# A change to a kernel

A Trainium2 kernel in Tile. Each change is traced through the code before it is run; then its result is given, and at the end why.

## The inputs

From the reference program:

~~~python
D_MODEL = 2048
BATCH = 1
SEQ = 256
DEPTH = 2
N_MIXERS = 3
ROPE_THETA = 500000.0
ROPE_FRACTION = 4
Q_BLOCK = 128
NORM_EPS = 1e-6
ADA_CHUNKS = 6
FFN_HIDDEN = -(-8 * D_MODEL // (3 * 256)) * 256
DA_HEADS = D_MODEL // 128
DA_QK_DIM = 64
DA_V_DIM = 2 * DA_QK_DIM
DA_Q_COLS = DA_HEADS * 2 * DA_QK_DIM
DA_IN = 2 * DA_Q_COLS + DA_HEADS * DA_V_DIM
SSD_INNER = 2 * D_MODEL
SSD_HEAD_DIM = 64
SSD_HEADS = SSD_INNER // SSD_HEAD_DIM
SSD_GROUPS = 8
SSD_HPG = SSD_HEADS // SSD_GROUPS
SSD_STATE = 128
SSD_CONV = 4
SSD_CHUNK = 128
SSD_CONV_DIM = SSD_INNER + 2 * SSD_GROUPS * SSD_STATE
SSD_IN = SSD_INNER + SSD_CONV_DIM + SSD_HEADS
SA_HEADS = D_MODEL // 128
SA_KV_HEADS = 4
SA_HEAD_DIM = 128
SA_REP = SA_HEADS // SA_KV_HEADS
IDX_HEADS = 16
IDX_DIM = 64
TOPK_MAX = 256
SA_IN = SA_HEADS * SA_HEAD_DIM + 2 * SA_KV_HEADS * SA_HEAD_DIM + IDX_HEADS * IDX_DIM + IDX_DIM + IDX_HEADS
kernel_name = 'hybrid_diffattn_ssd_dsa_block'
~~~

The reference program's inputs, by name, type and shape:

~~~text
x: float32 [1, 256, 2048]
c: float32 [1, 2048]
positions: int32 [1, 256]
norm1_g: float32 [2, 2048]
norm2_g: float32 [2, 2048]
ada_w: float32 [2, 2048, 12288]
ada_b: float32 [2, 12288]
ffn_w_gate_up: float32 [2, 2048, 11264]
ffn_w_down: float32 [2, 5632, 2048]
da_w_in: float32 [1, 2048, 6144]
da_w_out: float32 [1, 2048, 2048]
da_q_norm_g: float32 [1, 64]
da_k_norm_g: float32 [1, 64]
da_lambda_q1: float32 [1, 64]
da_lambda_k1: float32 [1, 64]
da_lambda_q2: float32 [1, 64]
da_lambda_k2: float32 [1, 64]
da_subln_g: float32 [1, 128]
ssd_w_in: float32 [1, 2048, 10304]
ssd_conv_w: float32 [1, 4, 6144]
ssd_conv_b: float32 [1, 6144]
ssd_dt_bias: float32 [1, 64]
ssd_a_log: float32 [1, 64]
ssd_d_skip: float32 [1, 64]
ssd_norm_g: float32 [1, 4096]
ssd_w_out: float32 [1, 4096, 2048]
sa_w_in: float32 [0, 2048, 4176]
sa_w_out: float32 [0, 2048, 2048]
sa_q_norm_g: float32 [0, 128]
sa_k_norm_g: float32 [0, 128]
sa_idx_k_norm_g: float32 [0, 64]
~~~

## The kernel

This version passes the check below. Parts that the changes do not touch are left out, as marked.

~~~python
import math
from collections import deque
from contextlib import ExitStack
import concourse.bass as bass
import concourse.tile as tile
from concourse import mybir
from concourse.bass_isa import ReduceOp
from concourse.masks import make_identity
from concourse._compat import with_exitstack
F32 = mybir.dt.float32
F32R = mybir.dt.float32r
BF16 = mybir.dt.bfloat16
I32 = mybir.dt.int32
AF = mybir.ActivationFunctionType
ALU = mybir.AluOpType
AX = mybir.AxisListType
PSUM = bass.MemoryType.PSUM
D = 2048
T = 256
F = 5632
EPS = 1e-6
NEG = -1.0e30
INV_FREQ = [1.0, 0.1939227432012558, 0.03760603070259094, 0.007292664609849453,
            0.0014142135623842478, 0.00027424818836152554, 5.3182957344688475e-05,
            1.0313385246263351e-05]
LAMBDA_INIT = 0.8 - 0.6 * math.exp(-0.3 * 0)
RAW_BUFS = 7
W_BUFS = 4
RIPE = 1
PACE = 4
EPI = 3
ADA_UNITS = 140
PIECES = {
    "da_w_in": [(c, 512) for c in range(0, 6144, 512)],
    "da_w_out": [(c, 512) for c in range(0, 2048, 512)],
    "ffn_w_gate_up": [(c, 512) for c in range(0, 11264, 512)],
    "ffn_w_down": [(c, 512) for c in range(0, 2048, 512)],
    "ssd_w_in": [(c, 512) for c in range(0, 8704, 512)] + [(8704, 384), (9088, 384), (9472, 384), (9856, 448)],
    "ssd_w_out": [(c, 512) for c in range(0, 2048, 512)],
}
GRANULES = [(0, 256), (256, 256), (512, 512), (1024, 512), (1536, 512)]
LAG = 2
class Laid:
    def __init__(self, ap, name, rows, layer=0):
        self.ap, self.pieces = ap, PIECES[name]
        self.at, n = {}, 0
        for col, w in self.pieces:
            self.at[col] = n, w
            n += w
        self.width = n
        self.base = layer * rows * n
    def unit(self, row, col, n):
        at, w = self.at[col]
        assert w == n and row % 256 == 0
        return bass.AP(tensor=self.ap.tensor, offset=self.ap.offset + self.base + row * self.width + 256 * at,
                       ap=[[2 * n, 128], [1, 2 * n]])
def lay(w, name):
    import numpy as np
    parts = []
    for m in w:
        blocks = [m[:, c:c + n].reshape(-1, 2, 128, n).transpose(0, 2, 1, 3).reshape(m.shape[0] // 256, -1)
                  for c, n in PIECES[name]]
        parts.append(np.concatenate(blocks, axis=1).reshape(-1))
    return np.ascontiguousarray(np.concatenate(parts)[None, :])
def lay_mods(w):
    import numpy as np
    parts = []
    for v, kt, n in ((0, 4, 256), (1, 4, 256), (2, 8, 128)):
        for f in range(v * D, v * D + D, n):
            parts.append(w[:, f:f + n].reshape(16 // kt, kt, 128, n).transpose(0, 2, 1, 3).reshape(-1))
    return np.ascontiguousarray(np.concatenate(parts)[None, :])
def two_pi_parts():
    r = 2.0 * math.pi
    c1 = math.floor(r * 512.0) / 512.0
    r -= c1
    c2 = math.floor(r * 2.0 ** 21) / 2.0 ** 21
    r -= c2
    c3 = math.floor(r * 2.0 ** 33) / 2.0 ** 33
    return c1, c2, c3, r - c3
@with_exitstack
def block_kernel(ctx: ExitStack, tc: tile.TileContext, x, c, positions, norm1_g, norm2_g, ada_w, ada_b,
# ... lines 82 to 92 left out
        def __init__(self, engine, key, cost):
            self.engine, self.key, self.cost = engine, key, cost
        def __getattr__(self, name):
            fn = getattr(self.engine, name)
            def issue(dst, *a, **k):
                load[self.key] += self.cost(dst, a, k)
                return fn(dst, *a, **k)
            return issue
    def columns(ap):
        n = 1
        for d in ap.shape[1:]:
            n *= d
        return n
    pe = Metered(pe, "pe", lambda d, a, k: columns(d) * (0.42 if a and a[0].dtype == F32R else 0.84) + 3)
    dve = Metered(dve, "dve", lambda d, a, k: columns(d) * 1.04 + 65)
    const = ctx.enter_context(tc.tile_pool(name="const", bufs=1))
    rawp = ctx.enter_context(tc.tile_pool(name="rawp", bufs=RAW_BUFS))
    wp = ctx.enter_context(tc.tile_pool(name="wp", bufs=W_BUFS))
    actp = ctx.enter_context(tc.tile_pool(name="actp", bufs=4))
    rowp = ctx.enter_context(tc.tile_pool(name="rowp", bufs=1))
    t2 = ctx.enter_context(tc.tile_pool(name="t2", bufs=4))
    sm = ctx.enter_context(tc.tile_pool(name="sm", bufs=16))
    psum = ctx.enter_context(tc.tile_pool(name="psum", bufs=4, space=PSUM))
    ctx.enter_context(tc.manual_schedule())
    def bank(tag):
        return psum.tile([128, 512], F32, tag=tag, name=tag, bufs={"mm": 4, "wk": 3, "po": 1}[tag])
    def tmp(name="tmp"):
        return t2.tile([128, 512], F32, tag="t2", name=name)
    def small(n, name="sm"):
        return sm.tile([128, 8], F32, tag="sm", name=name)[:, :n]
    def small128(name):
        return t2.tile([128, 512], F32, tag="t2", name=name)[:, :128]
    def bcast(ap1, n):
        return bass.AP(tensor=ap1.tensor, offset=ap1.offset, ap=[[0, 128], [1, n]])
    fifo = deque()
    lagging = []
    waiting = {"u": 0}
# ... lines 130 to 134 left out
    def take(what, n=1):
        while free[what] < n:
            yield
        free[what] -= n
    def give(what, n=1):
        free[what] += n
    active = []
    pending = deque()
    def start(gen):
        if next(gen, StopIteration) is not StopIteration:
            active.append(gen)
        return gen
    gap = {"n": 0}
    hurry = []
    def step_all():
        for g in list(active):
            if next(g, StopIteration) is StopIteration:
                active.remove(g)
        gap["n"] -= 1
        if pending and gap["n"] <= 0 and pending[0][0]():
            _, g, n = pending.popleft()
            gap["n"] = n
            if next(g, StopIteration) is not StopIteration:
                active.append(g)
    def room():
        if not ada.get("metered"):
            return True
        if max(load["dve"] + 1200.0 * len(ripe), load["dma"]) > load["pe"] + ada["metered"]:
            return False
        return True
# ... lines 165 to 183 left out
    def flush_jobs(left=0):
        while len(jobs) > left:
            jobs.popleft()()
            while ripe:
                ripe.popleft()[1]()
        while ripe:
            ripe.popleft()[1]()
    def flush_steps():
        while active or pending:
            step_all()
    def step_until(gen):
        while gen in active:
            step_all()
    def pop():
        kind, fn = fifo.popleft()
        if kind == "c":
            fn()
            return
        if waiting["u"] <= 1:
            low_parts()
        done = fn()
        waiting[kind] -= 1 if done is None else done
        if kind == "u":
            tick()
    def flush():
        low_parts()
        while fifo:
            pop()
    def call(fn):
        fifo.append(("c", fn))
    def split_unit(w, row, col, n, p=wp):
        raw = rawp.tile([128, 2, 512], F32, tag="raw", name="raw")
        load["dma"] += 1270.0
        sp.dma_start(raw.rearrange("p a n -> p (a n)")[:, :2 * n], w.unit(row, col, n))
        raw = raw.rearrange("p a n -> p (a n)")[:, :2 * n].rearrange("p (a n) -> p a n", n=n)
        wh = p.tile([128, 2, 512], F32R, tag="wh", name="wh", bufs=W_BUFS)
        wl = p.tile([128, 2, 512], F32R, tag="wl", name="wl", bufs=W_BUFS)
        act.copy(wh[:, :, :n], raw)
        low_parts()
        lagging.append(lambda: dve.tensor_tensor(wl[:, :, :n], raw, wh[:, :, :n].bitcast(F32),
                                                 op=ALU.subtract))
        return wh, wl
    def low_parts():
        while lagging:
            lagging.pop(0)()
    def push_unit(w, row, col, n, mm):
        while waiting["u"] >= limit["u"]:
            pop()
        u = split_unit(w, row, col, n)
        waiting["u"] += 1
        fifo.append(("u", lambda: mm(u)))
    def load_raw(ap):
        raw = rawp.tile([128, 2, 512], F32, tag="raw", name="raw").rearrange("p a n -> p (a n)")
        sp.dma_start(raw, ap)
        return raw
    def push_raw(ap, fn):
        while len(stream) > 3:
            stream.popleft()[1]()
        raw = load_raw(ap)
        stream.append([LAG, lambda: fn(raw)])
    def products(ps, hl, half, w, n, first, last):
        h, l = hl
        wh, wl = w
        for a in range(2):
            k = 2 * half + a
            pe.matmul(ps[:, :n], h[:, k, :], wh[:, a, :n], start=first and a == 0, stop=False)
            pe.matmul(ps[:, :n], h[:, k, :], wl[:, a, :n], start=False, stop=False)
            pe.matmul(ps[:, :n], l[:, k, :], wh[:, a, :n], start=False, stop=last and a == 1)
    def feature_products(bk, hl, half, w, n, first, last):
        h, l = hl
        wh, wl = w
        for a in range(2):
            k = 2 * half + a
            for v, m in ((wh, h), (wh, l), (wl, h)):
                for f in range(n // 128):
                    o = (f % 2) * 256
                    pe.matmul(bk()[f // 2][:, o:o + 256], v[:, a, f * 128:(f + 1) * 128],
                              m[:, k, :], start=first and a == 0 and v is wh and m is h and f % 2 == 0,
                              stop=last and a == 1 and v is wl, skip_group_check=True)
    class Banks:
        def __init__(self, tags=("mm", "mm")):
            self.tags = tags
            self.b = None
        def __call__(self):
            if self.b is None:
                self.b = [bank(t) for t in self.tags]
            return self.b
    tail = []
    def push_features(bk, hq, w, row, col, n, first, last):
        def run(u, half):
            feature_products(bk, hq(), half, u, n, first and half == 0, last and half == 1)
        for half in range(2):
            push_unit(w, row + half * 256, col, n, lambda u, half=half: run(u, half))
    def push_k4(bk, hq, w, row, col, n, first, last, keep=False, between=None):
        def run(u, half):
            def block(b):
                products(bk()[b], hq()[b], half, u, n, first and half == 0, last and half == 1)
            if keep:
                tail.append(block)
                return 0
            for b in range(2):
                block(b)
                if hurry and b == 0:
                    step_all()
            return 1
# ... lines 289 to 294 left out
    def act_tiles():
        return (actp.tile([128, 4, 256], F32R, tag="ah", name="ah"),
                actp.tile([128, 4, 256], F32R, tag="al", name="al"))
    def blocks(hl):
        return [tuple(t[:, :, b * 128:(b + 1) * 128] for t in hl) for b in range(2)]
    def split_act(parts):
        h, l = act_tiles()
        for at, src in parts:
            act.copy(at(h), src)
            dve.tensor_tensor(at(l), src, at(h).bitcast(F32), op=ALU.subtract)
        return blocks((h, l))
    ident = const.tile([128, 128], F32, name="ident")
    make_identity(nc, ident)
    class Columns:
        def __init__(self, groups, st, queue):
            self.groups = groups
            self.st = st
            for i, (_, aps) in enumerate(groups):
                r = 0
                for a in aps:
                    queue.dma_start(self.st[r:r + a.shape[0], i, :], a)
                    r += a.shape[0]
        def finish(self, i):
            t = self.groups[i][0]
            n = t.shape[1]
            ps = bank("wk")
            pe.transpose(ps[:, :n], self.st[:n, i, :], ident[:n, :n])
            dve.tensor_copy(t, ps[:, :n])
    gcols = const.tile([128, 65], F32, name="gcols")
    bias_cols = [const.tile([128, 64], F32, name=f"bias{l}") for l in range(2)]
    bias_rows = ada_b.rearrange("l (v k p) -> l v k p", v=6, p=128)
    crows = rowp.tile([16, 128], F32, tag="acc", name="crows", bufs=2)
    sp.dma_start(crows, c.rearrange("o (k p) -> (o k) p", p=128))
    cols0 = Columns([
# ... lines 329 to 332 left out
                    actp.tile([128, 8, 128], F32, tag="ah", name="stage"), act)
    xt = [const.tile([128, D], F32, name=f"x_{b}") for b in range(2)]
    xq = [[xt[b][:, q * 512:(q + 1) * 512] for q in range(4)] for b in range(2)]
    ones = const.tile([128, 1], F32, name="ones")
    pool.memset(ones, 1.0)
    neghalf = const.tile([128, 16], F32, name="neghalf")
# ... lines 339 to 342 left out
    subc = const.tile([128, 1], F32, name="subc")
    def rstd_of(ss, n, count, name, out=None):
        v = small(n, name) if out is None else out
        pool.tensor_scalar(v, ss, 1.0 / count, EPS, op0=ALU.mult, op1=ALU.add)
        pool.tensor_tensor(v, v, neghalf[:, :n], op=ALU.pow)
        return v
    ssq = [[const.tile([128, 4], F32, name=f"ssq_{l}_{b}") for b in range(2)] for l in range(2)]
    def square_sum(src, dst):
        j = tmp("junk")
        act.activation(j, src, AF.Square, accum_out=dst)
    mods = {}
    def ada_job(layer, vec, finish, gate=False):
        st = {}
        last = 16 if gate else 15
        def unit(hf, k):
            def run():
                col = vec * D + hf * 1024
                raw = rawp.tile([128, 2, 512], F32, tag="raw", name="raw")
# ... lines 361 to 366 left out
                def use():
                    if k == 0:
                        st["acc"] = rowp.tile([128, 1024], F32, tag="acc", name="acc", bufs=2)
                        dve.tensor_scalar(st["acc"], rv, cT[:, 0:1], None, op0=ALU.mult)
                    else:
                        acc = st["acc"]
                        dve.scalar_tensor_tensor(acc, rv, 1.0 / 128.0 if k == 16 else cT[:, k:k + 1], acc,
                                                 op0=ALU.mult, op1=ALU.add)
                    if k == last:
                        acc = st["acc"]
                        ripe.append([1, lambda: finish(acc, hf)])
                ripe.append([RIPE, use])
# ... lines 379 to 383 left out
    def to_cols(acc, finish, hf):
        def steps():
            if ada.get("by_pool"):
                row = rowp.tile([128, D], F32, tag="gate", name="row")
# ... lines 388 to 390 left out
                pool.dma_start(sums[hf].rearrange("k p -> (k p)")[None, :], row[0:1, 0:1024])
                t = tmp("sums")[:8, :128]
                pool.dma_start(t, sums[hf])
                for _ in range(10):
                    yield
                yield from take("wk")
                ps = bank("wk")
                pe.transpose(ps[:, :8], t, ident[:8, :8])
                yield
                finish(ps[:, :8])
                give("wk")
                return
            yield from take("wk")
            ps = bank("wk")
            for k in range(8):
                pe.matmul(ps[:, k:k + 1], acc[:, k * 128:(k + 1) * 128], ones, start=True, stop=True)
# ... lines 407 to 410 left out
    def fin_shift(key, bias):
        t = mods["T", key] = const.tile([128, 16], F32, name=f"sh{key}")
        def f(acc, hf):
            sl = slice(8 * hf, 8 * hf + 8)
            to_cols(acc, lambda ps: dve.tensor_tensor(t[:, sl], ps, bias[:, sl], op=ALU.add), hf)
        return f
    def fin_scale(key, bias, g):
        t = mods["S", key] = const.tile([128, 16], F32, name=f"sc{key}")
        def f(acc, hf):
            sl = slice(8 * hf, 8 * hf + 8)
            def finish(ps):
                dve.tensor_tensor(t[:, sl], ps, bias[:, sl], op=ALU.add)
                dve.scalar_tensor_tensor(t[:, sl], t[:, sl], 1.0, g[:, sl], op0=ALU.add, op1=ALU.mult)
            to_cols(acc, finish, hf)
        return f
    def fin_gate(key):
        def f(acc, hf):
            if hf == 0:
                mods["G", key] = rowp.tile([128, D], F32, tag="gate", name="gate")
            for i in range(2):
                o = hf * 1024 + i * 512
                pool.partition_all_reduce(mods["G", key][:, o:o + 512], acc[:, i * 512:(i + 1) * 512], 128,
                                          ReduceOp.add)
        return f
    class Norm:
        def __init__(self, par, S, Tm):
            self.par, self.S, self.Tm = par, S, Tm
            self.ps, self.r = {}, {}
            self.h, self.whole = {}, {}
        def rstd(self, b):
            s = small(1, "ssum")
            dve.tensor_reduce(s, ssq[self.par][b], axis=AX.X, op=ALU.add)
            self.r[b] = rstd_of(s, 1, D, "rstd")
        def scaled(self, b, q, on_dve=False):
            xn = tmp("xn")
            if on_dve:
                dve.tensor_scalar(xn, xq[b][q], self.r[b], None, op0=ALU.mult)
            else:
                act.mul(xn, xq[b][q], self.r[b])
            return xn
        def transposes(self, b, q, xn, tag="wk"):
            ps = bank(tag)
            for i in range(4):
                pe.transpose(ps[:, i * 128:(i + 1) * 128], xn[:, i * 128:(i + 1) * 128], ident)
            self.ps[b, q] = ps
        def finish(self, b, q, on_act=False, later=False):
            ps = self.ps.pop((b, q))
            hm = tmp("hm")
            if q not in self.whole:
                self.whole[q] = act_tiles()
# ... lines 461 to 472 left out
            for a in range(2):
                k2 = slice(2 * a, 2 * a + 2)
                act.copy(h[:, k2, :], hm3[:, k2, :])
            def low():
                for a in range(2):
                    k2 = slice(2 * a, 2 * a + 2)
                    dve.tensor_tensor(l[:, k2, :], hm3[:, k2, :], h[:, k2, :].bitcast(F32), op=ALU.subtract)
# ... lines 480 to 482 left out
        def push_q(self, q, w, col, n, bk, features=False, between=None):
            if features:
                push_features(bk, lambda: self.whole[q], w, q * 512, col, n, q == 0, q == 3)
            else:
                push_k4(bk, lambda: self.h[q], w, q * 512, col, n, q == 0, q == 3, between=between)
        def push(self, w, col, n, bk, features=False, after=None):
            for q in range(4):
                self.push_q(q, w, col, n, bk, features)
                if after and q == 1:
                    call(after)
    def ahead_unit(end, i):
        w, col, n = end["next"]
        end.setdefault("xs", []).append(split_unit(w, i * 256, col, n, end["xp"]))
    def cross(end, norm, w, col, n, bk, leave):
        resid, xs = end["resid"], end["xs"]
        def first(b, q, halves=(0, 1)):
            for i in halves:
                products(bk()[b], norm.h[q][b], i, xs[2 * q + i], n, q == 0 and i == 0, False)
# ... lines 501 to 514 left out
        low = norm.finish(0, 1, True, True)
# ... lines 516 to 520 left out
        def scale():
            xn[0] = norm.scaled(1, 0, True)
            xn[1] = norm.scaled(1, 1)
# ... lines 524 to 531 left out
        low = norm.finish(1, 1, True, True)
# ... lines 533 to 550 left out
    def residual(ps, b, ch, gate, par, final=False):
        t = tmp("res")
        dve.tensor_tensor(t, ps, gate[:, ch * 512:(ch + 1) * 512], op=ALU.mult)
        dve.tensor_tensor(xq[b][ch], xq[b][ch], t, op=ALU.add)
        if final:
            q = sp if ch == 3 else pool
            q.dma_start(out[0, b * 128:(b + 1) * 128, ch * 512:(ch + 1) * 512], xq[b][ch])
        else:
            square_sum(xq[b][ch], ssq[par][b][:, ch:ch + 1])
    def residuals(bk, ch, key, par, final=False, blocks=(0, 1)):
        for b in blocks:
            residual(bk()[b], b, ch, mods["G", key], par, final)
    ph = ExitStack()
    dc = ph.enter_context(tc.tile_pool(name="dc", bufs=1))
    op_ = ph.enter_context(tc.tile_pool(name="op", bufs=8))
    pha = ExitStack()
    dp = pha.enter_context(tc.tile_pool(name="dp", bufs=1))
    for b in range(2):
        sp.dma_start(xt[b], x[0, b * 128:(b + 1) * 128, :])
    wide = rowp.tile([128, D], F32, tag="gate", name="junk")
    rx = []
    def row_scale(b):
        s = small(1, "ssum")
        act.activation(wide, xt[b], AF.Square, accum_out=s)
        rx.append(rstd_of(s, 1, D, "rstd"))
    row_scale(0)
    ps = bank("wk")
    pe.transpose(ps[:, :16], crows, ident[:16, :16])
    cT = const.tile([128, 16], F32, name="cT")
    act.activation(cT, ps[:, :16], AF.Silu)
    cT32 = dp.tile([128, 512], F32, name="cT32").rearrange("p (k m) -> p k m", m=32)
    dve.tensor_copy(cT32, cT[:, :, None].to_broadcast([128, 16, 32]))
    row_scale(1)
    c32m = dp.tile([128, 128], F32, name="c32m")
    pool.memset(c32m, 1.0 / 32.0)
    gate0 = mods["G", "m0"] = rowp.tile([128, D], F32, tag="gate", name="gate")
    posi = dc.tile([128, 2], I32, name="posi")
    pool.dma_start(posi, positions.rearrange("o (b t) -> t (o b)", t=128))
    gbs, gcol = {}, {}
    for nm, g in (("q", q_g), ("k", k_g)):
        gbs[nm] = dc.tile([128, 16], F32, name=f"gb{nm}")
        pool.dma_start(gbs[nm], bcast(g[0], 16))
        gcol[nm] = dc.tile([128, 1], F32, name=f"gc{nm}")
        for cc in range(2):
            pool.dma_start(gcol[nm][64 * cc:64 * cc + 64, :], g[0].rearrange("(d o) -> d o", o=1))
    lv = dp.tile([128, 512], F32, tag="on", name="lv", bufs=1)[:, :256].rearrange("p (i d) -> p i d", d=64)
    for i, v in enumerate((lq1, lk1, lq2, lk2)):
        pool.dma_start(lv[:, i, :], bcast(v[0], 64))
    ls = dc.tile([128, 2], F32, name="ls")
    def rotary_tables():
        posf = dc.tile([128, 2], F32, name="posf")
        dve.tensor_copy(posf, posi)
        ang = dc.tile([128, 2, 8], F32, name="ang")
# ... lines 604 to 611 left out
        for name, off in (("sin", 0.0), ("cos", 0.25)):
            t = dc.tile([128, 2, 8], F32, name=name)
            kk = dc.tile([128, 2, 8], F32, name=name + "k")
            kh = dc.tile([128, 2, 8], F32, name=name + "h")
# ... lines 616 to 641 left out
        for nm, sc in (("q", 0.125), ("k", 1.0)):
            gb, gc = gbs[nm], gcol[nm]
            A = dc.tile([128, 2, 16], F32, name=f"A{nm}")
            Bt = dc.tile([128, 2, 16], F32, name=f"B{nm}")
# ... lines 646 to 659 left out
    nlam = dc.tile([128, 1], F32, name="nlam")
    negm = []
    for qb in range(2):
        m = dc.tile([128, 512], BF16, name=f"negm{qb}")
# ... lines 664 to 669 left out
    identb = dc.tile([128, 128], BF16, name="identb")
    dve.tensor_copy(identb, ident)
    S0 = const.tile([128, 16], F32, name="S0")
    T0 = const.tile([128, 16], F32, name="T0")
    xT = [dp.tile([128, 4, 256], F32, tag=t, name=f"x{t}", bufs=2) for t in ("qT", "qT", "kT", "kT")]
    whole, hq = {}, {}
    def turn_x(q, b):
        xn = tmp("xn")
        dve.tensor_scalar(xn, xq[b][q], rx[b], None, op0=ALU.mult)
        ps = bank("wk")
        for i in range(4):
            pe.transpose(ps[:, i * 128:(i + 1) * 128], xn[:, i * 128:(i + 1) * 128], ident)
        act.copy(xT[q][:, :, b * 128:(b + 1) * 128], ps.rearrange("p (k t) -> p k t", k=4))
    def modulate(gi):
        f, n = GRANULES[gi]
        hms = []
        for k in range(f // 128, (f + n) // 128, 2):
            q, half = k // 4, k % 4 // 2
            if q not in whole:
                whole[q] = act_tiles()
                hq[q] = blocks(whole[q])
            hm = tmp("hm").rearrange("p (k t) -> p k t", k=2)
            hms.append((k // 2, whole[q], slice(2 * half, 2 * half + 2), hm))
            for i in range(2):
# ... lines 694 to 696 left out
        for _, (h, l), k2, hm in hms:
            act.copy(h[:, k2, :], hm)
        yield
        for at, (h, l), k2, hm in hms:
# ... lines 701 to 703 left out
    def item(vec, f, u):
        at = ((vec * 8 + f // 256) * 4 + u) * 131072
        return bass.AP(tensor=ada_m.tensor, offset=ada_m.offset + at, ap=[[1024, 128], [1, 1024]])
    def sums_of(vec, f, n, tag):
        st, items = {}, []
        def use(raw, sub, u):
            if sub == 0 and u == 0:
                st["ps"] = bank(tag)
            o = sub * 256
            for a in range(4):
                k = 4 * u + a
                pe.matmul(st["ps"][32 * a:32 * a + 32, o:o + 256], cT32[:, k, :], raw[:, a * 256:(a + 1) * 256],
                          start=(u == 0), stop=(u == 3), tile_position=(0, 32 * a), skip_group_check=True)
            if u == 3 and o + 256 == n:
                st["sb"] = tmp("adasb")
                act.copy(st["sb"][:, :n], st["ps"][:, :n])
        for sub in range(n // 256):
            for u in range(4):
                items.append((item(vec, f + 256 * sub, u), lambda raw, sub=sub, u=u: use(raw, sub, u)))
        return st, items
    def granule(gi):
        f, n = GRANULES[gi]
# ... lines 726 to 728 left out
        for vec in range(2):
            st, items = sums_of(vec, f, n, ("po", "wk")[vec])
            def finish(vec=vec, st=st):
                ps2 = bank("wk")
                for i in range(nk):
                    pe.matmul(ps2[:, i:i + 1], st["sb"][:, i * 128:(i + 1) * 128], c32m[:, 0:1], start=True, stop=True)
                t = S0 if vec else T0
                dve.tensor_tensor(t[:, sl], ps2[:, :nk], b_cols[0, vec][:, sl], op=ALU.add)
                if vec:
                    dve.scalar_tensor_tensor(t[:, sl], t[:, sl], 1.0, n1c[0][:, sl], op0=ALU.add, op1=ALU.mult)
                    active.append(modulate(gi))
# ... lines 740 to 742 left out
    def gate_load():
        c = gate["next"]
        if c < 16 and not gate["raws"]:
            gate["next"] += 1
            for u in range(2):
                at = (64 + 2 * c + u) * 131072
                gate["raws"].append(load_raw(bass.AP(tensor=ada_m.tensor, offset=ada_m.offset + at,
                                                     ap=[[1024, 128], [1, 1024]])))
    def gate_sum():
# ... lines 752 to 754 left out
        c = gate["next"] - 1
        ps = bank("mm")
        for u, raw in enumerate(raws):
            for a in range(8):
# ... lines 759 to 761 left out
        sb = small128("gsum")
        act.copy(sb, ps[:, 0:128])
        def steps():
            yield
            pe.matmul(ps[:, 128:256], c32m, sb, start=True, stop=True, skip_group_check=True)
            yield
            o = slice(c * 128, c * 128 + 128)
            dve.tensor_tensor(gate0[:, o], gate0[:, o], ps[:, 128:256], op=ALU.add)
# ... lines 770 to 775 left out
    def epilogue(nm, dst, n, src):
# ... lines 777 to 779 left out
        for b in range(2):
            sq = tmp("sq")
            act.activation(sq, src[b], AF.Square)
            sqs.append(sq)
# ... lines 784 to 798 left out
        for b in range(2):
            rt = dp.tile([128, 8, 16], F32, tag="rt", name="rt", bufs=2)
# ... lines 801 to 811 left out
        for b in range(2):
            yield from take("wk")
            ps = bank("wk")
            for h in range(4):
                pe.transpose(ps[:, h * 128:(h + 1) * 128], src[b][:, h * 128:(h + 1) * 128], ident)
            yield
            act.activation(dst[:, :, b * 128:(b + 1) * 128], ps.rearrange("p (h t) -> p h t", h=4),
# ... lines 819 to 822 left out
    def complete(n):
        hg, i = keys[n]
        if i == 2:
            ready[n] = part[n]
            return
        def steps():
            while hg >= 2 and begun[hg - 2] < 3:
                yield
            nm = "qk"[i]
            dst = dp.tile([128, 4, 256], F32, tag=f"{nm}T", name=f"{nm}T", bufs=2)
            yield from epilogue(nm, dst, n, part[n])
        start(steps())
# ... lines 835 to 838 left out
    def attend(hg, qb, heads):
# ... lines 840 to 842 left out
        yield from take("wk", 2)
        sc = [bank("wk"), bank("wk")]
        s3 = [t.rearrange("p (h k) -> p h k", k=nk) for t in sc]
        for cc in range(2):
# ... lines 847 to 885 left out
        yield from take("wk")
        ps = bank("wk")
        p3 = ps.rearrange("p (h k) -> p h k", h=nh)
        for i in range(nh):
            for kb in range(qb + 1):
                pe.transpose(p3[:, i, kb * 128:(kb + 1) * 128], e[0][:, i, kb * 128:(kb + 1) * 128], ident)
        yield
        a = e[0]
        act.copy(a, p3)
        give("wk")
        yield
# ... lines 897 to 899 left out
        if heads[0] == 0:
            yield from take("po")
            pos[hg, qb] = bank("po")
        while (hg, qb) not in pos:
            yield
# ... lines 905 to 914 left out
        yield
        sq = tmp("osq")
        ss = small(4, "oss")
        for h in range(4):
# ... lines 919 to 927 left out
        on = dp.tile([128, 512], F32, tag="on", name="on", bufs=1)
# ... lines 929 to 933 left out
        yield from take("wk")
        ps = bank("wk")
        for h in range(4):
            pe.transpose(ps[:, h * 128:(h + 1) * 128], on[:, h * 128:(h + 1) * 128], ident)
        give("on")
        yield
        ps3 = ps.rearrange("p (h t) -> p h t", h=4)
        oh = op_.tile([128, 4, 128], F32R, tag="oh", name="oh")
        ol = op_.tile([128, 4, 128], F32R, tag="ol", name="ol")
# ... lines 943 to 950 left out
    rq = [[dc.tile([128, 8], F32, name=f"rq{hg}_{b}") for b in range(2)] for hg in range(4)]
    hold = {}
    def put_aside(n, bk):
        hg, i = keys[n]
        fresh = n not in part
        if fresh:
            tag = ("oh", "ol", "v")[i]
            part[n] = [(dp if i == 2 else op_).tile([128, 4, 128], F32, tag=tag, name=f"part{tag}",
                                                    bufs=8).rearrange("p a n -> p (a n)") for b in range(2)]
        for b in range(2):
            if fresh:
                act.copy(part[n][b], bk[b])
            else:
                dve.tensor_tensor(part[n][b], part[n][b], bk[b], op=ALU.add)
# ... lines 965 to 969 left out
        def run(u):
            assert half in made_halves
            for b in range(2):
                products(bk()[b], hq[q][b], half % 2, u, 512, first, last)
                if hurry and b == 0:
                    step_all()
# ... lines 976 to 978 left out
    A, B = 6, 12
# ... lines 980 to 986 left out
    def stays(at):
        n, others = order[at][0], set()
        for m, _ in order[at + 1:]:
            if m == n:
                return len(others) < 2
            others.add(m)
        return False
# ... lines 994 to 1016 left out
    def ada_items(n):
        for _ in range(n):
            if todo:
                (ap, use), finish = todo.popleft()
                push_raw(ap, use)
                if finish:
                    stream.append([LAG + 1, finish])
    open_ = set()
    pace = 0.0
    for at, (n, half) in enumerate(order):
# ... lines 1027 to 1032 left out
        if at in (3, 4, 6, 7, 9, 10):
# ... lines 1034 to 1057 left out
    def until_output(g):
        while len(oT[g]) < 2:
            step_all()
    def keep_sum():
        for b in range(2):
            act.copy(aside[b], bks[0]()[b])
    def read_x(b, qs):
        for q in qs:
            pool.dma_start(xq[b][q], x[0, b * 128:(b + 1) * 128, q * 512:(q + 1) * 512])
    def add_sums(ch):
        assert gate["next"] == 16 and not gate["raws"], gate["next"]
        if ch == 2:
            flush_jobs()
        for b in range(2):
            ps = (bks[ch] if ch else rest)()[b]
            if ch == 0:
                dve.tensor_tensor(aside[b], aside[b], ps, op=ALU.add)
                ps = aside[b]
            residual(ps, b, ch, mods["G", "m0"], 1)
        if ch == 0:
            read_x(0, (2, 3))
    def attention_over():
        flush_steps()
        hurry.clear()
        read_x(1, range(4))
        pha.close()
        phx = end["phx"] = ExitStack()
        end["xp"] = phx.enter_context(tc.tile_pool(name="xp0", bufs=1))
# ... lines 1086 to 1097 left out
        push_k4(bks[ch] if ch else rest, lambda g=g: oT[g], wo, g * 512, ch * 512, 512, ch == 0 or ch == 3 and g == 0,
                g == 3, ch == 3 and g >= 2, between=lambda ahead=ahead: [ahead_unit(end, i) for i in ahead])
        if (ch, g) in ((0, 3), (2, 3), (3, 0)):
            call(lambda i={0: 1, 2: 0, 3: 2}[ch]: add_sums(i))
    def leave_da():
        end["phx"].close()
        ph.close()
    def dump(end):
        flush()
        for b in range(2):
            for t in tail:
                t(b)
            end["resid"](b)
        end["leave"]()
        for b in range(2):
            sp.dma_start(out[0, b * 128:(b + 1) * 128, :], xt[b])
    end.update(resid=lambda b: residuals(bks[3], 3, "m0", 1, blocks=(b,)), leave=leave_da)
    if upto == "da":
        dump(end)
        return
    def ffn(layer, end, first_jobs, final):
        key = f"f{layer}"
        st = {}
        top, low = ExitStack(), ExitStack()
        wgu, wdn = ffn_gu[layer], ffn_dn[layer]
        norm = Norm(1, mods["S", key], mods["T", key])
        def enter():
            end["leave"]()
            if layer == 0:
                ssd_consts()
            st["low"] = low.enter_context(tc.tile_pool(name=f"low{layer}", bufs=1))
            st["top"] = top.enter_context(tc.tile_pool(name=f"top{layer}", bufs=1))
            first_jobs()
            ada.update(rate=len(jobs) / 164, metered=0, by_pool=True)
        aT = []
        def gate_done(bk, sg):
            for b in range(2):
                t = tmp("sg")
                act.activation(t, bk()[b], AF.Silu)
                sg.append(t)
        def up_done(j, bk, sg):
            for b in range(2):
                dve.tensor_tensor(sg[b], sg[b], bk()[b], op=ALU.mult)
            def rest():
                yield
                t = st["top" if j < 6 else "low"].tile([128, 4, 256], F32, name=f"aT_{j}")
                for b in range(2):
                    ps = bank("wk")
                    for i in range(4):
                        pe.transpose(ps[:, i * 128:(i + 1) * 128], sg[b][:, i * 128:(i + 1) * 128], ident)
                    act.copy(t[:, :, b * 128:(b + 1) * 128], ps.rearrange("p (k t) -> p k t", k=4))
                aT.append(t)
            active.append(rest())
        hl = {}
        def split(j):
            hl[j] = split_act([(lambda t, a=a: t[:, 2 * a:2 * a + 2, :], aT[j][:, 2 * a:2 * a + 2, :])
                               for a in range(2)])
        for j in range(11):
            sg = []
            bk = Banks()
            if j == 0:
                cross(end, norm, wgu, 0, 512, bk, enter)
            else:
                norm.push(wgu, j * 512, 512, bk)
            call(lambda bk=bk, sg=sg: gate_done(bk, sg))
            bk = Banks()
            norm.push(wgu, F + j * 512, 512, bk, after=(lambda: split(0)) if j == 10 else None)
            call(lambda j=j, bk=bk, sg=sg: up_done(j, bk, sg))
            if layer == 0 and j in (2, 4):
                call(ssd_load if j == 2 else ssd_finish)
        nxt = {"next": (ssd_in[0], 9856, 448)}
        def down():
            flush_jobs()
            ada_job(layer, 5, fin_gate(key), gate=True)
            ada["rate"] = 34 / 72
        def free_top():
            top.close()
            if not final:
                phx = ExitStack()
                nxt["xp"] = phx.enter_context(tc.tile_pool(name=f"xp{layer + 1}", bufs=1))
                nxt["leave"] = lambda: (phx.close(), low.close())
        call(down)
        bks = [Banks(t) for t in (("mm", "mm"), ("mm", "mm"), ("wk", "wk"), ("wk", "po"))]
        order = [(j, ch) for j in range(9) for ch in range(4)]
        order += [(j, ch) for j in (9, 10) for ch in range(3)] + [(9, 3), (10, 3)]
        for j, ch in order:
            if (j, ch) == (0, 2):
                call(flush_steps)
            if not final and (j, ch) in ((9, 0), (9, 1), (9, 2), (10, 0)):
                ahead_unit(nxt, ch if j == 9 else 3)
            push_k4(bks[ch], lambda j=j: hl[j], wdn, j * 512, ch * 512, 512, j == 0, j == 10, j >= 9 and ch == 3)
            if ch == 0 and j < 10:
                call(lambda j=j: split(j + 1))
            if (j, ch) == (6, 0):
                call(free_top)
            if j == 10 and ch < 3:
                if ch == 0:
                    call(flush_jobs)
                call(lambda ch=ch: residuals(bks[ch], ch, key, 0, final))
        nxt["resid"] = lambda b: residuals(bks[3], 3, key, 0, final, blocks=(b,))
        if final:
            flush()
            for b in range(2):
                for t in tail:
                    t(b)
                nxt["resid"](b)
            low.close()
        return nxt
    H = {}
    def ssd_consts():
        const2 = ctx.enter_context(tc.tile_pool(name="const2", bufs=1))
        for nm, n in (("cw0", 96), ("cw1", 96), ("cb", 80), ("dsk", 64), ("aneg", 64), ("dtb", 64)):
            H[nm] = const2.tile([128, n], F32, name=nm)
    def ssd_load():
        cwv = conv_w[0].rearrange("w (k p) -> (w k) p", p=128)
        H["cols"] = Columns([(H["cw0"], [cwv[0:96]]), (H["cw1"], [cwv[96:192]]),
                             (H["cb"], [conv_b[0].rearrange("(k p) -> k p", p=128),
                                        ssd_ng[0].rearrange("(k p) -> k p", p=128)])],
                            rawp.tile([128, 8, 128], F32, tag="raw", name="stage"), pool)
        for nm, v in (("dsk", d_skip), ("aneg", a_log), ("dtb", dt_bias)):
            act.dma_start(H[nm], bcast(v[0], 64))
    def ssd_finish():
        for i in range(3):
            H["cols"].finish(i)
        act.activation(H["aneg"], H["aneg"], AF.Exp)
        dve.tensor_scalar(H["aneg"], H["aneg"], -1.0, None, op0=ALU.mult)
    def jobs0():
        ada_job(1, 0, fin_shift("m1", b_cols[1, 0]))
        ada_job(1, 1, fin_scale("m1", b_cols[1, 1], n1c[1]))
        ada_job(1, 3, fin_shift("f1", b_cols[1, 3]))
        ada_job(1, 4, fin_scale("f1", b_cols[1, 4], n2c[1]))
# ... lines 1229 to 1233 left out
    S = {}
    norm = Norm(0, mods["S", "m1"], mods["T", "m1"])
    acd = tc.dram_tile([64, 256], F32, name="acd")
    def enter():
        end["leave"]()
        S["y0"] = ph.enter_context(tc.tile_pool(name="y0", bufs=1))
        sd = phd.enter_context(tc.tile_pool(name="sd", bufs=1, side="right"))
        S["cb"] = sd.tile([128, 8, 384], F32, name="cb")
        for nm in ("dt", "acum"):
            S[nm] = sd.tile([128, 2, 64], F32, name=nm)
        for nm in ("toend", "eac1"):
            S[nm] = sd.tile([128, 64], F32, name=nm)
        S["gp"] = phd.enter_context(tc.tile_pool(name="gp", bufs=1, side="right"))
        bp = S["bp"] = phb.enter_context(tc.tile_pool(name="bp", bufs=1, side="right"))
        S["all1"] = bp.tile([128, 128], F32, name="all1")
        pool.memset(S["all1"], 1.0)
        tri = S["tri"] = bp.tile([128, 128], F32, name="tri")
# ... lines 1251 to 1253 left out
        S["bc"] = bp.tile([128, 16, 256], F32, name="bc")
        ada_job(1, 2, fin_gate("m1"), gate=True)
        ada.update(rate=0.0)
    def tap(j, ct):
        t = H[f"cw{j // 2}"]
        i = (j % 2) * 48 + ct
        return t[:, i:i + 1]
    def conv_tile(src, d, ct):
        act.activation(d, src, AF.Identity, bias=H["cb"][:, ct:ct + 1], scale=tap(3, ct))
        for j in range(3):
            m = 3 - j
            dve.scalar_tensor_tensor(d[:, m:], src[:, :256 - m], tap(j, ct), d[:, m:], op0=ALU.mult, op1=ALU.add)
    def conv_features(banks, n, dst, cts):
        for k in range(n):
            conv_tile(banks[k // 2][:, (k % 2) * 256:(k % 2) * 256 + 256], dst[:, k, :], cts + k)
            yield
        act.activation(dst, dst, AF.Silu)
        yield
    def conv_tokens(banks, n, dst, cts):
        for b in range(2):
            act.copy(dst[:, :, b * 128:(b + 1) * 128], banks[b][:, :n * 128].rearrange("p (k c) -> p k c", k=n))
        yield
        def transposes(p):
            ps = bank("wk")
            for i in range(min(2, n - p)):
                for b in range(2):
                    pe.transpose(ps[:, i * 256 + b * 128:i * 256 + (b + 1) * 128],
                                 dst[:, p + i, b * 128:(b + 1) * 128], ident)
            return ps
        yield from take("wk")
        ps = transposes(0)
# ... lines 1285 to 1295 left out
    def step_sizes(ps):
        bp, dt, acum = S["bp"], S["dt"], S["acum"]
        xr, e, z, z2, s = [bp.tile([128, 2, 64], F32, name=f"dt_{i}") for i in range(5)]
        for b in range(2):
# ... lines 1300 to 1317 left out
        dve.tensor_tensor(s, s, z, op=ALU.mult)
        dve.scalar_tensor_tensor(dt, xr, 0.0, s, op0=ALU.max, op1=ALU.add)
        dve.tensor_tensor(z, dt, H["aneg"][:, None, :].to_broadcast([128, 2, 64]), op=ALU.mult)
        yield
        yield from take("wk")
        ps = bank("wk")
        for b in range(2):
            pe.matmul(ps[:, b * 64:(b + 1) * 64], S["tri"], z[:, b, :], start=True, stop=True)
# ... lines 1326 to 1333 left out
        yield from take("wk")
        ps = bank("wk")
        for b in range(2):
            pe.transpose(ps[0:64, b * 128:(b + 1) * 128], acum[:, b, :], ident)
        yield
        at = bp.tile([64, 256], F32, name="at")
# ... lines 1340 to 1343 left out
    def state_products():
        bc, cb, tri = S["bc"], S["cb"], S["tri"]
        for g in range(8):
            yield from take("wk")
            ps = bank("wk")
            pe.matmul(ps[:, 0:256], bc[:, g, 0:128], bc[:, 8 + g, :], start=True, stop=True)
            pe.matmul(ps[:, 256:384], bc[:, g, 128:256], bc[:, 8 + g, 128:256], start=True, stop=True)
            if g % 2:
                yield
            dve.tensor_tensor(cb[:, g, 0:128], ps[:, 0:128], tri, op=ALU.mult)
            act.copy(cb[:, g, 128:256], ps[:, 128:256])
            dve.tensor_tensor(cb[:, g, 256:384], ps[:, 256:384], tri, op=ALU.mult)
            give("wk")
        yield
        phb.close()
        S["y1"] = ph.enter_context(tc.tile_pool(name="y1", bufs=1))
        S["gq"] = phq.enter_context(tc.tile_pool(name="gq", bufs=1, side="right"))
        load_decay(0)
        yield
    def hb(ap):
        return ap[:, :, None].to_broadcast([128, 8, 64])
    def h3(ap):
        return ap.rearrange("p (h d) -> p h d", d=64)
    def x_steps(g, banks):
        gp, h0 = S["gp"], 8 * g
        xc = gp.tile([128, 4, 256], F32, tag="xc", name="xc")
        yield from conv_features(banks, 4, xc, 4 * g)
        for b in range(2):
            yield from take("wk")
            ps = bank("wk")
            for i in range(4):
                pe.transpose(ps[:, i * 128:(i + 1) * 128], xc[:, i, b * 128:(b + 1) * 128], ident)
            yield
            if b == 0:
                while g and ("done", g - 1) not in S:
                    yield
                xdt = S["xdt", g] = gp.tile([128, 2, 512], F32, tag="xdt", name="xdt")
                xsd = S["xsd", g] = gp.tile([128, 2, 512], F32, tag="xsd", name="xsd")
            dve.tensor_tensor(h3(xdt[:, b, :]), h3(ps), hb(S["dt"][:, b, h0:h0 + 8]), op=ALU.mult)
            dve.tensor_tensor(h3(xsd[:, b, :]), h3(ps), hb(H["dsk"][:, h0:h0 + 8]), op=ALU.mult)
            give("wk")
    def load_decay(g):
        abc = S["abc", g] = S["gq"].tile([128, 8, 256], F32, tag="abc", name="abc")
        sp.dma_start(abc, bass.AP(tensor=acd.tensor, offset=acd.offset + 8 * g * 256,
                                  ap=[[0, 128], [256, 8], [1, 256]]))
    def y_steps(g, banks):
# ... lines 1390 to 1392 left out
        sz = S["gq"].tile([128, 2, 512], F32, tag="sz", name="sz")
# ... lines 1394 to 1404 left out
        def masked(b):
            cbd = cb[:, g, 0:128] if b == 0 else cb[:, g, 256:384]
            dve.tensor_tensor(dec[b], dec[b], cbd[:, None, :].to_broadcast([128, 8, 128]), op=ALU.mult)
        def intra(b):
            py = bank("wk")
            for h in range(8):
                pe.matmul(py[:, h * 64:(h + 1) * 64], dec[b][:, h, :], xdt[:, b, h * 64:(h + 1) * 64],
                          start=True, stop=True)
            return py
# ... lines 1414 to 1424 left out
        py0 = intra(0)
        xe = tmp("xe")
        dve.tensor_tensor(h3(xe), h3(xdt[:, 0, :]), hb(S["toend"][:, h0:h0 + 8]), op=ALU.mult)
        yield
# ... lines 1429 to 1434 left out
        yield from take("po")
        pi = bank("po")
        pe.matmul(pi, cb[:, g, 128:256], xe, start=True, stop=True)
        dve.tensor_tensor(y[0], y[0], sz[:, 0, :], op=ALU.mult)
# ... lines 1439 to 1442 left out
        square_sum(y[0], ss[0])
        yi = tmp("yi")
        dve.tensor_tensor(h3(yi), h3(pi), hb(S["eac1"][:, h0:h0 + 8]), op=ALU.mult)
        dve.tensor_tensor(y[1], y[1], yi, op=ALU.add)
# ... lines 1447 to 1457 left out
        yT = S["yT", g] = S["y0" if g < 4 else "y1"].tile([128, 2, 4, 128], F32, name=f"yT{g}")
        for b in range(2):
            yield from take("wk")
            ps = bank("wk")
            for i in range(4):
                pe.transpose(ps[:, i * 128:(i + 1) * 128], y[b][:, i * 128:(i + 1) * 128], ident)
            if b:
                S["done", g] = True
# ... lines 1466 to 1474 left out
    for col, n in ((9856, 448), (8192, 512), (8704, 384), (9088, 384), (9472, 384)):
# ... lines 1476 to 1488 left out
                def then():
                    yield from last
                    yield from state_products()
# ... lines 1492 to 1494 left out
        call(take_bc)
    hl = {}
    def split(cp, g):
        if g == 7 and cp == 0:
            flush_steps()
        hl[cp, g] = split_act([(lambda t, b=b: t[:, :, b * 128:(b + 1) * 128], S["yT", g][:, b]) for b in range(2)])
    call(lambda: ada.update(rate=len(jobs) / ADA_UNITS))
    for g in range(8):
        bk = Banks()
        norm.push(wi, 4096 + g * 512, 512, bk, True)
        def take_x(g=g, bk=bk):
            if g:
                step_until(xg[g - 1])
            xg[g] = start(x_steps(g, bk()))
# ... lines 1509 to 1511 left out
        def take_z(g=g, bk=bk):
            yg[g] = start(y_steps(g, bk()))
# ... lines 1514 to 1516 left out
    def free_work():
        phq.close()
        phd.close()
        phx = ExitStack()
        nxt["xp"] = phx.enter_context(tc.tile_pool(name="xp_s", bufs=1))
        nxt["leave"] = lambda: (phx.close(), ph.close())
# ... lines 1523 to 1533 left out
    for g, ch in order:
# ... lines 1535 to 1540 left out
        if g >= 4 and g < 6 and ch >= 2:
            ahead_unit(nxt, 2 * (g - 4) + ch - 2)
        push_k4(bks[ch], lambda cp=cp, g=g: hl[cp, g], wo, g * 512, ch * 512, 512, g == 0, g == 7, g >= 6 and ch == 3)
        if g == 7 and ch < 3:
            if ch == 0:
# ... lines 1546 to 1553 left out
_INS = ['x', 'c', 'positions', 'norm1_g', 'norm2_g', 'ada_w', 'ada_b', 'ada_m', 'ffn_w_gate_up', 'ffn_w_down',
# ... lines 1555 to 1557 left out
def kernel(**inputs):
# ... lines 1559 to 1563 left out
    for name in _INS:
# ... lines 1565 to 1571 left out
        args.append(nc.dram_tensor(f"in_{name}", a.shape, mybir.dt.from_np(a.dtype), kind="ExternalInput").ap())
    o = nc.dram_tensor("out_0", (1, T, D), F32, kind="ExternalOutput").ap()
# ... lines 1574 to 1578 left out
~~~

## The check

Each version is built for the chip and then run in the instruction-level simulator with its race detector on. The run must end, and the outputs must be finite and agree with the reference within bounds. A version can fail by a data race, a semaphore race, a deadlock, NaN or inf, wrong values, a read of memory that it has not written, or a refusal by the build. The simulator fills memory that was never written with NaN and refuses most reads of bytes that still belong to an earlier tile. Tile gives a tile its slot at its first write; tiles of one tag take their slots in the order in which the code first writes them, while other ready work may be reordered; a deadlock over slots is found when the kernel is built.

## Change 1, to the kernel above

~~~diff
--- before.py
+++ after.py
@@ -11,6 +11,7 @@
 F32R = mybir.dt.float32r
 BF16 = mybir.dt.bfloat16
 I32 = mybir.dt.int32
+U16 = mybir.dt.uint16
 AF = mybir.ActivationFunctionType
 ALU = mybir.AluOpType
 AX = mybir.AxisListType
@@ -1140,18 +1141,24 @@
                 dve.tensor_tensor(sg[b], sg[b], bk()[b], op=ALU.mult)
             def rest():
                 yield
-                t = st["top" if j < 6 else "low"].tile([128, 4, 256], F32, name=f"aT_{j}")
+                t = st["top" if j < 6 else "low"].tile([128, 8, 256], U16, name=f"aT_{j}")
                 for b in range(2):
-                    ps = bank("wk")
-                    for i in range(4):
-                        pe.transpose(ps[:, i * 128:(i + 1) * 128], sg[b][:, i * 128:(i + 1) * 128], ident)
-                    act.copy(t[:, :, b * 128:(b + 1) * 128], ps.rearrange("p (k t) -> p k t", k=4))
+                    halves = t2.tile([128, 1024], U16, tag="t2", name="halves")
+                    act.copy(halves.rearrange("p (h n) -> p h n", h=2),
+                             sg[b].bitcast(U16).rearrange("p (n h) -> p h n", h=2))
+                    yield
+                    act.dma_start_transpose(t[:, :, b * 128:(b + 1) * 128], halves)
+                    yield
                 aT.append(t)
             active.append(rest())
         hl = {}
+        def word(j, a):
+            w = tmp("word")
+            act.copy(w.bitcast(U16).rearrange("p (k t h) -> p h k t", k=2, h=2),
+                     aT[j].rearrange("p (h k) t -> p h k t", h=2)[:, :, 2 * a:2 * a + 2, :])
+            return w.rearrange("p (k t) -> p k t", k=2)
         def split(j):
-            hl[j] = split_act([(lambda t, a=a: t[:, 2 * a:2 * a + 2, :], aT[j][:, 2 * a:2 * a + 2, :])
-                               for a in range(2)])
+            hl[j] = split_act([(lambda t, a=a: t[:, 2 * a:2 * a + 2, :], word(j, a)) for a in range(2)])
         for j in range(11):
             sg = []
             bk = Banks()
~~~

### Trace

**Step 1. Hunks.**
- Header: adds `U16 = mybir.dt.uint16`.
- `rest()` in `up_done`: `aT_j` changes from `[128, 4, 256]` F32 to `[128, 8, 256]` U16. For each `b`, four PE transposes, a `wk` bank and an ACT copy become a `halves` tile (tag `t2`, `[128, 1024]` U16), an ACT copy, a yield, `act.dma_start_transpose`, and a yield.
- New `word(j, a)`: `tmp("word")` (tag `t2`) is filled by ACT from `aT[j]`.
- `split(j)`: the sources are now `word(j, 0)` and `word(j, 1)`.

**Step 2. Sizes.** `aT_j` was 4·256·4 = 4096 bytes and is now 8·256·2 = 4096. `halves` is 1024·2 = 2048 bytes, equal to `[128, 512]` F32. No pool grows.

**Step 3. Does the split into half-words keep the bits?** `sg[b].bitcast(U16)` is `[128, 1024]`. The pattern `(n h) -> p h n` puts the low halves in columns 0..511 and the high halves in 512..1023. ScalarE computes in fp32, and integers up to 65535 are exact there, so a uint16-to-uint16 copy keeps every bit pattern. It writes no PSUM, so the narrow-write rule is not met. Values are intact.

**Step 4. Indices through the transpose.** The input is 128 partitions (tokens) by 1024 columns, and the output slice is `[128, 8, 128]`. Block k of the output takes columns 128k..128k+127, so blocks 0..3 are low halves and 4..7 are high halves. In `word`, `(h k) t` with h=2 gives h strides of 1024 elements, and `2 * a:2 * a + 2` picks features 2a and 2a+1. The destination `(k t h)` with k=2, h=2 leaves t=256, with h innermost. For a=1, k=0, t=255, the source blocks are 2 and 6, and the destination is half-words 510 and 511. The word is rebuilt with the low half first. Shapes agree: `[128, 2, 2, 256]` on both sides.

**Step 5. Is the DMA legal?** The Trainium skill's DMA page asks for HWDGE, a destination in SBUF, 2-byte elements, partitions in multiples of 16 and 32-byte alignment. ACT is HWDGE. The slice starts at byte 0 or 256 of a row, and 128 is a multiple of 16. The page names bf16 and fp16 as examples of its 2-byte rule; uint16 has the same width. Its warning is about two transposing streams at once. Every printed transpose is issued from ACT, so there is one stream. The skill does not say how the builder treats a three-dimensional output; that remains a small risk.

**Step 6. Are the bytes written before they are read?** `aT.append(t)` follows both DMA issues, and `split` reads `aT[j]` under that name. After `up_done(j)`, `rest` needs five further steps after its first: tick 1 ends at the opening yield, 2 copies half 0, 3 issues DMA 0, 4 copies half 1, 5 issues DMA 1, and 6 appends. The next gate projection has eight units, each with a tick, so for j < 10 it completes before `up_done(j+1)` and before `gate_done(j+1)` asks for two new tiles. For j=10, `split(10)` is called after (9,0), long afterwards. Tile tracks the DMA-to-copy dependence itself.

**Step 7. Slots of tag `t2`.** The pool is `bufs=4`, under `manual_schedule()`. The users in this stretch are `sg[0]` and `sg[1]`, `halves`, `word` and `sums`. `sg` is written in `gate_done` and last read in `rest`, so it is live through the eight units of the up projection. `sums` is written in `to_cols` when `by_pool` is set, then `for _ in range(10): yield`, then read by `pe.transpose`. It is therefore live for more than ten ticks. Previously `split` took no `t2` tile and `rest` took none, so the peak was two `sg` plus `sums`.

During an ordinary `rest`: sg0, sg1, sums and halves make 4. The second `halves` can take the slot of sg0, whose last reader is already issued. This fits.

**Step 8. `split(0)` at j=10.** It runs after q==1 of the last up projection, before `up_done(10)`. Both words are made while the list is built: `[(lambda ..., word(j, a)) for a in range(2)]`. So word 1 is written before any reader of word 0 is issued. Live tiles are sg0, sg1, word 0 and word 1, which is 4. Is `sums` live then?

`enter` sets `rate=len(jobs) / 164, metered=0, by_pool=True`. With `metered` 0, `room()` returns True, so no throttling is seen in the printed lines. Layer 0's `jobs0` holds four non-gate jobs of two halves with 16 uses each, 128 in all by `last = 15`. The rate is 0.78 per tick, so a finish falls about every 20.5 ticks and the last at about 164, plus `RIPE` and one more tick.

Units: `cross` starts with four ahead units, leaving about 4, then 8 for up 0, then 160, about 172 in all. `split(0)` comes four units before the end, near tick 168. The last `sums` is loaded near 166 to 170 and lives past 177. The places of `tick`, `enter` and the start of `steps` are partly left out, so these numbers may shift by a few ticks.

**Step 9. `split(1)`, a second meeting.** After `up_done(10)` come `down` and then the two units of (0,0). Tick 1 starts `rest(10)`. Tick 2 copies half 0 and stops at the yield before `act.dma_start_transpose`. Then `split(1)` is called near tick 174. Live tiles are sg1 (reader not issued), halves 0 (reader not issued), word 0 and word 1, which again makes 4. A `sums` loaded at any tick from about 164 to 174 is the fifth. If jobs are late instead, `down` calls `flush_jobs()`, which pushes the remaining finishes just before this point, and `call(flush_steps)` comes only at (0,2), after `split(1)`.

**Step 10. What a fifth tile does.** Word 1's `act.copy` needs a slot. The releases are: sg by `rest`'s ACT copy, later in program order; `sums` by a later PE transpose issued in `steps`; word 0 by `act.copy(at(h), src)`, later on the same in-order ACT queue. With `sums` still unread in program order and word 0's reader behind word 1's writer on ACT, no release can come first. That is a slot cycle, found at build.

**Step 11. Remaining places.** The removed `bank("wk")` in `rest` took no `take`, so no count changes. `free_top` at (6,0) comes after `split(6)`, so tiles in `top` (j < 6) have been read. Later splits find two words and at most one `sums`, and fit.

**Step 12. Weighing.** Data layout, dtypes, ordering and space hold. The fault is the `t2` budget: two words at once, beside two `sg` tiles or an `sg` plus an unissued `halves`, leave no slot for the long-lived `sums`, and the job rate places the last one there. The uncertainty is the exact tick, in partly hidden lines. The forecast is a slot deadlock found when the kernel is built, with a pass possible if the last `sums` misses both splits.

Verdict before the run: it deadlocks (chance of passing: 36 in 100).

### Result

The version deadlocked.

~~~text
DeadlockException: Deadlock detected!
Tile word_8952 (needed by I-8953, InstTensorCopy from kernel.py::1157) is waiting for a slot of tag 't2' of pool 't2' (bufs=4); all of that tag's slots are held by sg_8864, sg_8866, sums_8924, word_8950.
Tile raw_9099 (needed by I-9100, InstDMACopy from kernel.py::367) is waiting for a slot of tag 'raw' (without tag= or offset=, a tile's tag is its name) of pool 'rawp' (bufs=7); all of that tag's slots are held by raw_8944, raw_8972, raw_8990, raw_9008, raw_9026, raw_9048, raw_9069.
If the tiles on a line above must be live at the same time, raise bufs= for their tag or give some of them another tag.
  line 1581, in kernel: with tile.TileContext(nc) as tc:
~~~

## Trying a fix

Steps 8 and 10 found this. In `split(0)`, `sg_8864`, `sg_8866`, `sums_8924` and `word_8950` hold tag `t2`, and `word_8952` is the fifth. The line for `raw_9099` is likely downstream. Both new kinds of tile need slots outside `t2`, with each word read before the next.

~~~diff
--- before.py
+++ after.py
@@ -1144,5 +1144,5 @@
                 t = st["top" if j < 6 else "low"].tile([128, 8, 256], U16, name=f"aT_{j}")
                 for b in range(2):
-                    halves = t2.tile([128, 1024], U16, tag="t2", name="halves")
+                    halves = st["low"].tile([128, 1024], U16, tag="halves", name="halves", bufs=1)
                     act.copy(halves.rearrange("p (h n) -> p h n", h=2),
                              sg[b].bitcast(U16).rearrange("p (n h) -> p h n", h=2))
@@ -1154,10 +1154,10 @@
         hl = {}
         def word(j, a):
-            w = tmp("word")
+            w = st["low"].tile([128, 512], F32, tag="word", name="word", bufs=1)
             act.copy(w.bitcast(U16).rearrange("p (k t h) -> p h k t", k=2, h=2),
                      aT[j].rearrange("p (h k) t -> p h k t", h=2)[:, :, 2 * a:2 * a + 2, :])
             return w.rearrange("p (k t) -> p k t", k=2)
         def split(j):
-            hl[j] = split_act([(lambda t, a=a: t[:, 2 * a:2 * a + 2, :], word(j, a)) for a in range(2)])
+            hl[j] = split_act((lambda t, a=a: t[:, 2 * a:2 * a + 2, :], word(j, a)) for a in range(2))
         for j in range(11):
             sg = []
~~~

Tag `t2` returns to its users before the change. The generator makes word 1 only after `split_act` has issued both readers of word 0, and each `halves` has its DMA issued before the next, so one slot each suffices. The `low` pool grows by 4096 bytes per partition; the printed pools suggest that this fits. The remaining risk is that space and the transpose itself, whose values no run has yet checked. Chance of passing: 77 in 100.

The patched version passed the check.

The run confirms that the patch cures the fault for the check: the build ends and the transposed values agree with the reference; the patched version was not run on a chip. The change is kept whole. Given up are 4096 bytes per partition in `low` and some overlap: word 1 waits for both readers of word 0, and the second `halves` for the first one's DMA. No hunk was run alone.

## Why change 1 failed

The deciding rule comes from the check's slot rule: tiles that must be live together need a slot each, and the build deadlocks when every holder's release depends on the waiting write, through an in-order engine queue or through data. Standing later in program order is not enough by itself, since ready work on another engine may go first. Before the change, `split` read `aT[j]` directly and `rest` copied from a `wk` bank, so neither took a `t2` tile beside `sg` and `sums`.

On a chip. The build stops while the instructions are being ordered, so no program exists and nothing reaches a chip.

On a chip. The build stops while the instructions are being ordered, so no program exists and nothing reaches a chip.

The trace in hindsight. The forecast was right. Step 8 decided it, and step 10 gave the reason that no slot is freed. Recounted: 4·2·16 = 128 uses, 128/164 = 0.78, 16/0.78 = 20.5 ticks, 4 + 8 + 160 = 172 units. One detail of step 10 is incomplete: it names `act.copy(at(h), src)` as the release of word 0, but `split_act` reads `src` once more in the `dve.tensor_tensor` subtract. That subtract needs the result of the same `act.copy`, so both wait for word 1's write and the conclusion stands. Step 10 also gives too little for `sums`, whose reader is on another engine and is not held back by program order alone. The likely link, inferred because the message does not print it and lines of `tick` and `to_cols` are left out, is that the transpose comes at least ten ticks after the load, behind products on the PE queue that need `hl[0]`, and so word 1. The ticks in steps 6, 8 and 9 rest on `tick`, on the place in `cross` where `enter` is called and on the end of `to_cols`, which are left out; the result settles that a `sums` was live. Step 9's second meeting at `split(1)` was not shown by any run; the patched version lacks it, as `word` and `halves` both left `t2`. Step 5's doubt about the transpose's three-dimensional output is settled for the builder and the simulator by the patched version.

To carry over. When a change adds temporaries to a shared tag, count the tiles unread at each call site, including those of a generator that yields many times between load and read, and check whether a list builds all its tiles before the first is consumed.
